# A change to a kernel

A Trainium2 kernel in Tile. Each change is traced through the code before it is run; then its result is given, and at the end why.

## The inputs

From the reference program:

~~~python
D_MODEL = 1024
BATCH = 1
SEQ = 1024
DEPTH = 1
CTX_LEN = 256
GRID_W = 64
D_CONV = 1024
CONV_W = 3
N_Q_HEADS = 8
N_KV_HEADS = 2
HEAD_DIM = 128
GROUP = N_Q_HEADS // N_KV_HEADS
ROPE_THETA = 10000.0
D_FF = 2816
Q_BLOCK = 128
EPS = 1e-6
N_MOD = 9
Q_W = N_Q_HEADS * HEAD_DIM
KV_W = N_KV_HEADS * HEAD_DIM
PIECE_WIDTHS = (D_CONV, D_CONV, D_CONV, Q_W, KV_W, KV_W, 2 * D_MODEL)
D_IN = int(sum(PIECE_WIDTHS))
SPLITS = tuple(int(s) for s in np.cumsum(PIECE_WIDTHS)[:-1])
kernel_name = "hybrid_shortconv_gqa_macaron_dit_layer"
_drawn_inputs = setup_inputs
def setup_inputs(seed: int = 0) -> dict:
    key = jax.random.key(seed)
    ks = jax.random.split(key, 24)
    def nrm(k, shape, scale):
        return jax.random.normal(k, shape, jnp.float32) * scale
    def gain(k, shape):
        return 1.0 + 0.1 * jax.random.normal(k, shape, jnp.float32)
    L = DEPTH
    return {
        "x": nrm(ks[0], (BATCH, SEQ, D_MODEL), 1.0),
        "c": nrm(ks[1], (BATCH, D_MODEL), 1.0),
        "ctx": nrm(ks[2], (BATCH, CTX_LEN, D_MODEL), 1.0),
        "c_ctx": nrm(ks[3], (D_MODEL,), 1.0),
        "w_mod": nrm(ks[4], (L, D_MODEL, N_MOD * D_MODEL), 0.5 * D_MODEL ** -0.5),
        "b_mod": nrm(ks[5], (L, N_MOD * D_MODEL), 0.02),
        "norm1_g": gain(ks[6], (L, D_MODEL)),
        "norm2_g": gain(ks[7], (L, D_MODEL)),
        "norm3_g": gain(ks[8], (L, D_MODEL)),
        "ffn1_w_in": nrm(ks[9], (L, D_MODEL, 2 * D_FF), D_MODEL ** -0.5),
        "ffn1_w_out": nrm(ks[10], (L, D_FF, D_MODEL), D_FF ** -0.5),
        "w_in": nrm(ks[11], (L, D_MODEL, D_IN), D_MODEL ** -0.5),
        "conv_w": nrm(ks[12], (L, CONV_W, D_CONV), CONV_W ** -0.5),
        "q_norm_g": gain(ks[13], (L, HEAD_DIM)),
        "k_norm_g": gain(ks[14], (L, HEAD_DIM)),
        "w_branch_conv": nrm(ks[15], (L, D_CONV, D_MODEL), D_CONV ** -0.5),
        "w_branch_attn": nrm(ks[16], (L, Q_W, D_MODEL), Q_W ** -0.5),
        "w_out": nrm(ks[17], (L, D_MODEL, D_MODEL), D_MODEL ** -0.5),
        "ffn2_w_in": nrm(ks[18], (L, D_MODEL, 2 * D_FF), D_MODEL ** -0.5),
        "ffn2_w_out": nrm(ks[19], (L, D_FF, D_MODEL), D_FF ** -0.5),
        "final_g": gain(ks[20], (D_MODEL,)),
    }
def setup_inputs(seed=0):
    import zlib
    import numpy as np
    out = dict(_drawn_inputs(seed))
    spreads = {}
    factors = {'ctx': 8.0,
     'c_ctx': 5.192,
     'b_mod': 2.722,
     'norm1_g': 3.453,
     'norm3_g': 4.015,
     'q_norm_g': 8.0,
     'k_norm_g': 8.0}
    for name, (base, spread) in spreads.items():
        noise = np.random.default_rng([zlib.crc32(name.encode()), seed]).standard_normal(out[name].shape)
        drawn = base * np.exp(spread * noise) if base else spread * noise
        out[name] = __import__('jax').numpy.asarray(drawn.astype(out[name].dtype))
    for name, factor in factors.items():
        out[name] = (out[name] * factor).astype(out[name].dtype)
    return out
~~~

## The kernel

This version passes the check below. Parts that the changes do not touch are left out, as marked.

~~~python
import math
from contextlib import ExitStack
import concourse.bass as bass
import concourse.tile as tile
from concourse import mybir
from concourse._compat import with_exitstack
from concourse.masks import make_identity
F32 = mybir.dt.float32
F32R = mybir.dt.float32r
I32 = mybir.dt.int32
AF = mybir.ActivationFunctionType
ALU = mybir.AluOpType
AX = mybir.AxisListType
PSUM = bass.MemoryType.PSUM
DRAM = bass.MemoryType.DRAM
P = 128
D = 1024
KD = D // P
L = 1024
CT = 256
FF = 2816
NH = FF // P
HD = 128
NQ = 8
NKV = 2
EPS = 1e-6
SCALE = HD ** -0.5
D_IN = 6656
O_BG, O_CG, O_VC, O_Q, O_K, O_V, O_GC, O_GA = 0, 1024, 2048, 3072, 4096, 4352, 4608, 5632
C0, C1, CC = ("l", 0, 512), ("l", 512, 512), ("c", 0, CT)
A_BUFS = 38
W_BUFS = 4
AHEAD = 2
SIDE_FROM = 6
STEPS = (0, 12, 12, 12, 10, 8, 14)
WAIT = 4
SLOT = 1024
@with_exitstack
def tile_dit_layer(
    ctx: ExitStack,
    tc: tile.TileContext,
    x: bass.AP,
    c: bass.AP,
    ctxt: bass.AP,
    c_ctx: bass.AP,
    w_mod: bass.AP,
    b_mod: bass.AP,
    norm1_g: bass.AP,
    norm2_g: bass.AP,
    norm3_g: bass.AP,
    ffn1_w_in: bass.AP,
    ffn1_w_out: bass.AP,
    w_in: bass.AP,
    conv_w: bass.AP,
    q_norm_g: bass.AP,
    k_norm_g: bass.AP,
    w_bc: bass.AP,
    w_ba: bass.AP,
    w_out: bass.AP,
    ffn2_w_in: bass.AP,
    ffn2_w_out: bass.AP,
    final_g: bass.AP,
    rope: bass.AP,
    out: bass.AP,
):
    nc = tc.nc
    strict = [False]
    class Engine:
        def __init__(self, engine):
            self.engine = engine
        def __getattr__(self, name):
            def issue(*args, **kw):
                inst = getattr(self.engine, name)(*args, **kw)
                if strict[0]:
                    tc.keep_in_program_order(inst)
                return inst
            return issue
    act, dve, pool, pe, sp = (Engine(e) for e in (nc.scalar, nc.vector, nc.gpsimd, nc.tensor, nc.sync))
    const = ctx.enter_context(tc.tile_pool(name="const", bufs=1))
    apool = ctx.enter_context(tc.tile_pool(name="apool", bufs=A_BUFS))
    wpool = ctx.enter_context(tc.tile_pool(name="wpool", bufs=5))
    tpool = ctx.enter_context(tc.tile_pool(name="tpool", bufs=11))
    spool = ctx.enter_context(tc.tile_pool(name="spool", bufs=4))
    psum = ctx.enter_context(tc.tile_pool(name="psum", bufs=4, space=PSUM))
    dram = ctx.enter_context(tc.tile_pool(name="dram", bufs=1, space=DRAM))
    n_tiles = [0]
    def uniq(s):
        n_tiles[0] += 1
        return f"{s}_{n_tiles[0]}"
    def atile(name, shape=(P, SLOT), dt=F32):
        return apool.tile(list(shape), dt, tag="A", name=uniq(name))
    def ttile(name, n=512, dt=F32):
        t = tpool.tile([P, 512], dt, tag="t", name=uniq(name))
        return t[:, :n]
    def small(name, n, dt=F32):
        return spool.tile([P, n], dt, tag=f"s{n}_{name}", name=uniq(name))
    def ps_s(n=512):
        return psum.tile([P, 512], F32, tag="s", name=uniq("ps"), bufs=5)[:, :n]
    def ps_t(n=512):
        return psum.tile([P, 512], F32, tag="t", name=uniq("pt"), bufs=2)[:, :n]
    def ps_o(n=512):
        return psum.tile([P, 512], F32, tag="o", name=uniq("po"), bufs=1)[:, :n]
    def matmul(out, w, x, start, stop, pinned=False):
        inst = pe.matmul(out, w, x, start=start, stop=stop)
        if pinned:
            tc.keep_in_program_order(inst)
    def transpose(out, in_, pinned=False):
        n = in_.shape[0]
        inst = pe.transpose(out, in_, ident[:n, :n])
        if pinned:
            tc.keep_in_program_order(inst)
    def load(out, in_, pinned=False):
        inst = sp.dma_start(out=out, in_=in_)
        if pinned:
            tc.keep_in_program_order(inst)
    ident = const.tile([P, P], F32, name="ident")
    make_identity(nc, ident[:])
    ones = const.tile([P, 1], F32, name="ones")
    dve.memset(ones[:], 1.0)
    ones_r = const.tile([P, 1], F32R, name="ones_r")
    act.copy(out=ones_r[:], in_=ones[:])
    cols = const.tile([P, P], F32, name="cols")
    bcol = const.tile([P, 72], F32, name="bcol")
    voff, n_vec = {}, [0]
    def load_vectors(group, rows):
        raw = ttile("vraw", P)
        r0 = 0
        for name, v in rows:
            n = v.shape[0] // P
            load(out=raw[r0 : r0 + n, :], in_=v.rearrange("(a b) -> a b", b=P))
            voff[name] = n_vec[0] + r0
            r0 += n
# ... lines 133 to 138 left out
    def col(name, k=0):
        o = voff[name] + k
        return cols[:, o : o + 1]
    silu_c = const.tile([P, 16], F32, name="silu_c")
    act.activation(out=silu_c[:], in_=cols[:, :16], func=AF.Silu)
    modl = const.tile([P, 72], F32, name="modl")
    modc = const.tile([P, 40], F32, name="modc")
    def split(src, hi, lo, lo_eng=None, hi_eng=None):
        if hi_eng is dve:
            dve.tensor_copy(out=hi, in_=src)
        else:
            act.copy(out=hi, in_=src)
        (lo_eng or dve).tensor_sub(out=lo, in0=src, in1=hi.bitcast(F32))
    def load_parts(name, src, pinned=False):
        t = atile(name, (P, 2, 512), F32R)
        raw = t[:, 1].bitcast(F32)
        load(raw, src, pinned)
        split(raw, t[:, 0], t[:, 1])
        return t
    def load_w(src, shape, lo_eng=None, pinned=False):
        raw = wpool.tile([P, SLOT], F32, tag="raw", name=uniq("raw"), bufs=3)
        hi = wpool.tile([P, SLOT], F32R, tag="wh", name=uniq("wh"), bufs=W_BUFS)
        lo = wpool.tile([P, SLOT], F32R, tag="wl", name=uniq("wl"), bufs=W_BUFS)
        a, b = shape
        n = a * b
        v = lambda t: t[:, :n].rearrange("p (a b) -> p a b", a=a)
        load(v(raw), src, pinned)
        split(raw[:, :n], hi[:, :n], lo[:, :n], lo_eng)
        return v(hi), v(lo)
    def load_cols(w, o, lo_eng=None, pinned=False):
        return load_w(w[:, o : o + P].rearrange("(k p) n -> p k n", p=P), (KD, P), lo_eng, pinned)
    def mm3(ps, terms, k0=0, k1=None):
        last = len(terms) - 1
        for i, (wh, wl, xh, xl) in list(enumerate(terms))[k0:k1]:
            matmul(ps, wh, xh, start=(i == 0), stop=False)
            matmul(ps, wh, xl, start=False, stop=False)
            matmul(ps, wl, xh, start=False, stop=(i == last))
    def rsqrt_cols(a, n):
        y = small("rs_y", n)
        t = small("rs_t", n)
        dve.tensor_scalar(
            out=y[:].bitcast(I32), in0=a.bitcast(I32), scalar1=-0.5, scalar2=1597463007.0,
            op0=ALU.mult, op1=ALU.add,
        )
        for _ in range(3):
            dve.scalar_tensor_tensor(out=t[:], in0=y[:], scalar=-0.5, in1=y[:], op0=ALU.mult, op1=ALU.mult)
            dve.tensor_mul(out=t[:], in0=t[:], in1=a)
            dve.scalar_tensor_tensor(out=y[:], in0=t[:], scalar=1.5, in1=y[:], op0=ALU.add, op1=ALU.mult)
        return y
    def rstd_cols(accs, n, dim):
        nt = n // P
        pss = ps_t(nt)
        for j in range(nt):
            for i, acc in enumerate(accs):
                matmul(
                    pss[:, j : j + 1], acc[:, j * P : (j + 1) * P], ones[:], start=(i == 0),
                    stop=(i == len(accs) - 1), pinned=True,
                )
        a = small("rs_a", nt)
        dve.tensor_scalar(out=a[:], in0=pss, scalar1=dim * EPS, scalar2=None, op0=ALU.add)
        return rsqrt_cols(a[:], nt)
    def bcast(y, n):
        pr = ps_t(n)
        for j in range(n // P):
            transpose(pr[:, j * P : (j + 1) * P], y[:, j : j + 1].to_broadcast([P, P]), pinned=True)
        return pr
    def later_mod(m, halves=(0, 1), streams=None):
        if streams is None:
            streams = (0, 1) if m < 5 else (0,)
        for half in halves:
# ... lines 209 to 234 left out
            for (ah, al), v in zip(parts, streams):
# ... lines 236 to 241 left out
                for j in range(4):
                    sp.dma_start(out=mcol[:, j : j + 1], in_=row[:1, j * P : (j + 1) * P])
                c0 = m * 8 + half * 4
                dve.tensor_add(out=mod[:, c0 : c0 + 4], in0=mcol[:], in1=bcol[:, c0 : c0 + 4])
            yield
    def fetch_mod(m, half):
        raws = []
        for kk in range(KD // 2):
            raw = atile("rawm", (P, 2, 512))
            o = m * D + half * 512
            load(out=raw[:], in_=w_mod[0, kk * 256 : (kk + 1) * 256, o : o + 512].rearrange("(a p) n -> p a n", p=P))
            raws.append(raw)
        return raws
    def column_adds(m, half, pm, streams):
        c0 = m * 8 + half * 4
        for i, v in enumerate(streams):
            dve.tensor_add(
                out=(modl, modc)[v][:, c0 : c0 + 4], in0=pm.rearrange("p (k v) -> p v k", v=len(streams))[:, i],
                in1=bcol[:, c0 : c0 + 4],
            )
# ... lines 262 to 276 left out
    def second_mod(m, half, raws):
# ... lines 278 to 288 left out
        pr = ps_s()
        matmul(pr[:1], ones_r[:], ah, start=True, stop=False)
        matmul(pr[:1], ones_r[:], al, start=False, stop=True)
        row = ttile("mrow")
        act.copy(out=row[:1], in_=pr[:1])
# ... lines 294 to 299 left out
    def norm_gain(name, m, gname):
        g = {}
        for s in "l" if m >= 5 else "lc":
            g[s] = const.tile([P, 8], F32, name=f"{name}_{s}")
            part_gain(g[s], m, gname, s, 0, 8)
        return g
    def part_gain(t, m, gname, s, a, b):
        mod, c0, o = (modl if s == "l" else modc), (m + 1) * 8, voff[gname]
        dve.tensor_scalar(
            out=t[:, a:b], in0=mod[:, c0 + a : c0 + b], scalar1=1.0, scalar2=math.sqrt(D), op0=ALU.add, op1=ALU.mult
        )
        dve.tensor_mul(out=t[:, a:b], in0=t[:, a:b], in1=cols[:, o + a : o + b])
    def half_gate(name, m):
        g = {}
        for s, mod in (("l", modl), ("c", modc)):
            if s == "c" and m >= 5:
                continue
            t = const.tile([P, 8], F32, name=f"{name}_{s}")
            dve.tensor_scalar(out=t[:], in0=mod[:, m * 8 : (m + 1) * 8], scalar1=0.5, scalar2=None, op0=ALU.mult)
            g[s] = t
        return g
    class Latents:
        def __init__(self, name):
            self.name, self.t = name, {}
        def pair(self, k, i):
            if (k, i) not in self.t:
                self.t[k, i] = atile(self.name, (P, 2, 512))
            return self.t[k, i]
        def __call__(self, k, ch):
            s, o, n = ch
            a = o % 512
            return self.pair(k % 4, o // 512)[:, k // 4, a : a + n]
    class Context:
        def __init__(self, name, dt=F32):
            self.t = [atile(name, (P, 4, CT), dt) for _ in range(2)]
        def __call__(self, k, ch=CC):
            return self.t[k // 4][:, k % 4]
    def sum_squares(xs, ch):
        n = ch[2]
        acc, acc2 = ttile("sq_acc", n), ttile("sq_acc2", n)
        for k in range(KD):
            sq = (acc, acc2)[k] if k < 2 else ttile("sq", n)
            act.activation(out=sq, in_=xs(k, ch), func=AF.Square)
            if k >= 2:
                a, eng = ((acc, dve), (acc2, pool))[k % 2]
                eng.tensor_add(out=a, in0=a, in1=sq)
        dve.tensor_add(out=acc, in0=acc, in1=acc2)
        return acc
    def modulated_norm(xs, hh, hl, ch, gain, mod, m):
        s, o, n = ch
        acc = sum_squares(xs, ch)
        yield
        y = rstd_cols([acc], n, D)
        yield
        pr = bcast(y, n)
        for k in range(KD):
            if k:
                yield
            t = ttile("nt", n)
            dve.tensor_mul(out=t, in0=xs(k, ch), in1=pr)
            dve.tensor_scalar(
                out=t, in0=t, scalar1=gain[s][:, k : k + 1], scalar2=mod[s][:, m * 8 + k : m * 8 + k + 1],
                op0=ALU.mult, op1=ALU.add,
            )
            split(t, hh(k, ch), hl(k, ch), dve if k % 3 == 0 else pool)
        yield
    mods = {"l": modl, "c": modc}
    def run(steps, n=None):
        if n is None:
            for _ in steps:
                pass
        else:
            for _ in range(n):
                next(steps, None)
    def out_pieces(w, js, spare=False):
        ws = {}
        for j in js:
            t = atile("raw") if spare else wpool.tile([P, SLOT], F32, tag="raw", name=uniq("raw"), bufs=3)
            load(t[:], w[j * P : (j + 1) * P, :])
            for half in range(2):
                wt = wpool.tile([P, 2, 512], F32R, tag="wh", name=uniq("wo"), bufs=W_BUFS)
                split(t[:, half * 512 : (half + 1) * 512], wt[:, 0], wt[:, 1])
                ws[j, half] = wt
        return ws
    class Winograd:
        def __init__(self, xs, gain, mod, m, pairs, plain=False, ahead=3, side_from=None):
            self.xs, self.gain, self.mod, self.m, self.plain = xs, gain, mod, m, plain
            self.r = {i: [None] * 4 for i in range(8)}
            self.n_ahead, self.side, self.started, self.n_left = ahead, None, [], 0
            self.source, self.ready = self.lefts(pairs, side_from), []
        def keep(self, i, k, src, lo_eng=None):
            t = atile(f"r{i}", (P, 2, 512), F32R)
            split(src, t[:, 0], t[:, 1], lo_eng)
            self.r[i][k] = t
        def modulated(self, out, k, ch, pr):
            dve.tensor_mul(out=out, in0=self.xs(k, ch), in1=pr)
            self.shifted(out, k)
        def shifted(self, out, k):
            act.activation(
                out=out, in_=out, func=AF.Identity, scale=self.gain[:, k : k + 1],
                bias=self.mod[:, self.m * 8 + k : self.m * 8 + k + 1],
            )
        def norm0(self, in_place=False):
            acc = sum_squares(self.xs, C0)
            yield
            y = rstd_cols([acc], 512, D)
            yield
            pr = bcast(y, 512)
            self.h0 = [self.xs.pair(k, 0) if in_place else atile("h0", (P, 2, 512)) for k in range(4)]
            for i in range(2):
                for k in range(4):
                    h = self.h0[k][:, i]
                    self.modulated(h, k + 4 * i, C0, pr)
                    self.keep(1 + i, k, h, pool if i else None)
                yield
        def square(self, d):
            if d == 0:
                self.acc = [ttile("sq_acc")]
            sq = self.acc[0] if d == 0 else ttile("sq")
            act.activation(out=sq, in_=self.xs(d, C1), func=AF.Square)
            if d == KD - 1:
                self.acc.append(sq)
            elif d:
                dve.tensor_add(out=self.acc[0], in0=self.acc[0], in1=sq)
        def norm1(self):
            y = rstd_cols(self.acc, 512, D)
            yield
            pr = bcast(y, 512)
            yield
            t12, t22 = {}, {}
            def scaled(k):
                t22[k] = ttile("h22")
                if self.plain:
                    self.r[0][k] = atile("h12", (P, 2, 512))
                    t12[k] = self.r[0][k][:, 0]
                else:
                    t12[k] = ttile("h12")
                for t, i in ((t12[k], k), (t22[k], k + 4)):
                    dve.tensor_mul(out=t, in0=self.xs(i, C1), in1=pr)
                    self.shifted(t, i)
            scaled(0)
            for k in range(4):
                f, b12, b22 = self.h0[k], t12[k], t22[k]
                t1, t2, t3 = ttile("nt"), ttile("nt"), ttile("nt")
                pool.tensor_sub(out=t1, in0=b12, in1=f[:, 0])
                self.keep(3, k, b22)
                dve.tensor_sub(out=t3, in0=b22, in1=b12)
                if k < 3:
                    scaled(k + 1)
                dve.tensor_sub(out=t2, in0=b22, in1=t1)
                self.keep(7, k, t3)
                self.keep(5, k, t1, pool)
                self.keep(6, k, t2)
                dve.tensor_sub(out=t2, in0=t2, in1=f[:, 1])
                self.keep(4, k, t2, pool)
                yield
        def part_second(self, k):
            t = self.r[0][k]
            h = atile("r0", (P, 2, 512), F32R)
            split(t[:, 0], h[:, 0], h[:, 1])
            self.r[0][k] = h
        def parts(self, k, ch):
            t = self.r[(1, 2, 0, 3)[2 * (ch == C1) + k // 4]][k % 4]
            return t[:, 0], t[:, 1]
        def lefts(self, pairs, side_from):
            def cols(src):
                t = wpool.tile([P, SLOT], F32, tag="raw", name=uniq("raw"), bufs=3)
                load(t[:].rearrange("p (k n) -> p k n", n=P), src.rearrange("(k p) n -> p k n", p=P))
                return t[:, :512], t[:, 512:]
            def parts(src):
                tag = "wh" if self.n_ahead == 4 and 4 <= self.n_left < 8 else "wl"
                self.n_left += 1
                t = wpool.tile([P, 2, 512], F32R, tag=tag, name=uniq(tag), bufs=W_BUFS)
                split(src, t[:, 0], t[:, 1], self.lo_eng)
                return t
            n = self.n_ahead
            for a, _ in pairs[:n]:
                yield from map(parts, cols(a))
            for j, (wa, wb) in enumerate(pairs):
                side = side_from is not None and j >= side_from
                a, b = cols(wa), cols(wb)
                s1, s2, s3 = ttile("s1"), ttile("s2"), ttile("s3")
                pool.tensor_add(out=s1, in0=b[0], in1=b[1])
                pool.tensor_sub(out=s2, in0=s1, in1=a[0])
                pool.tensor_sub(out=s3, in0=a[0], in1=b[0])
                if j >= n:
                    yield from map(parts, a)
                yield parts(s2)
                yield parts(s3)
                if side:
                    yield parts(b[0])
                yield parts(b[1])
                yield parts(s1)
                pool.tensor_sub(out=s2, in0=a[1], in1=s2)
                yield parts(s2)
                if side_from is not None and j == side_from - 1:
                    for wa, wb in pairs[:side_from]:
                        yield from map(parts, cols(wa) + cols(wb))
        def prefetch(self, n, lo_engines=(None, None)):
            while len(self.ready) < n:
                self.lo_eng = lo_engines[len(self.ready) % 2]
                w = next(self.source, None)
                if w is None:
                    break
                self.ready.append(w)
        def left(self):
            self.prefetch(4)
            return self.ready.pop(0)
        def terms(self, ps, w, i, k):
            r = self.r[i][k]
            wh, wl = (w[:, v, k * P : (k + 1) * P] for v in range(2))
            matmul(ps, wh, r[:, 0], start=k == 0, stop=False)
            matmul(ps, wh, r[:, 1], start=False, stop=False)
            matmul(ps, wl, r[:, 0], start=False, stop=k == 3)
        def product(self, i):
            w, ps = self.left(), ps_s()
            for k in range(4):
                self.terms(ps, w, i, k)
            if self.side:
                self.side(i, w)
            return ps
        def first(self):
            u, c = ttile("u"), ttile("c")
            act.copy(out=u, in_=self.product(1))
            dve.tensor_add(out=c, in0=u, in1=self.product(2))
            return u, c
        def start(self, norm):
            for _ in range(self.n_ahead):
                t = wpool.tile([P, 2, 512], F32, tag="wh", name=uniq("uc"), bufs=W_BUFS)
                u, c = t[:, 0], t[:, 1]
                act.copy(out=u, in_=self.product(1))
                run(norm, 1)
                dve.tensor_add(out=c, in0=u, in1=self.product(2))
                self.started.append((u, c))
            run(norm)
        def start_together(self):
            n = self.n_ahead
            ws = [self.ready.pop(0) for _ in range(2 * n)]
            uc = [atile("uc", (P, 2, 512)) for _ in range(n)]
            ps = [ps_s() for _ in range(n)]
            def together(i, js, ps):
                for k in range(4):
                    for j in js:
                        self.terms(ps[j], ws[2 * j + i - 1], i, k)
            for js in ((0, 1), (2, 3)):
                together(1, js, ps)
                yield
                for j in js:
                    act.copy(out=uc[j][:, 0], in_=ps[j])
                yield
            for js in ((0, 1), (2, 3)):
                p2 = {j: ps_s() for j in js}
                together(2, js, p2)
                yield
                for j in js:
                    dve.tensor_add(out=uc[j][:, 1], in0=uc[j][:, 0], in1=p2[j])
                    self.started.append((uc[j][:, 0], uc[j][:, 1]))
                yield
        def next_first(self):
            return self.started.pop(0) if self.started else self.first()
        def second(self, u):
            v, b = ttile("v"), ttile("b")
            dve.tensor_add(out=u, in0=u, in1=self.product(6))
            dve.tensor_add(out=v, in0=u, in1=self.product(7))
            if self.side:
                self.side(0, self.left())
            dve.tensor_sub(out=b, in0=v, in1=self.product(4))
            return v, b
        def third(self, u, v):
            p5 = self.product(5)
            dve.tensor_add(out=v, in0=v, in1=p5)
            dve.tensor_add(out=u, in0=u, in1=p5)
            dve.tensor_add(out=u, in0=u, in1=self.product(3))
            return u, v
        def ffn(self, w_o, gate, last_chunks, after):
            def hidden(a, b, j, ch):
                if j % 2 == 0:
                    t = atile("hid", (P, 2, 512), F32R)
                    g = t[:, 0], t[:, 1]
                else:
                    g = ttile("gh", dt=F32R), ttile("gl", dt=F32R)
                act.activation(out=a, in_=a, func=AF.Silu)
                dve.tensor_mul(out=a, in0=a, in1=b)
                split(a, *g)
                hid[j, ch] = g
            for pr in range(NH // 2):
                hid = {}
                js = (2 * pr, 2 * pr + 1)
                if pr == 0:
                    self.start(self.norm1())
# ... lines 590 to 597 left out
                for ch in (C0, C1) if pr < NH // 2 - 1 else last_chunks:
# ... lines 599 to 601 left out
                    for dt in range(KD):
# ... lines 603 to 605 left out
                        for j in (2 * pr, 2 * pr + 1):
                            wt = ws[j, dt // 4]
                            gh, gl = hid[j, full]
                            terms.append((wt[:, 0, c : c + P], wt[:, 1, c : c + P], gh[:, a : a + n], gl[:, a : a + n]))
                        mm3(po, terms)
                        dve.scalar_tensor_tensor(
                            out=xs(dt, ch), in0=po, scalar=gate[:, dt : dt + 1], in1=xs(dt, ch),
                            op0=ALU.mult, op1=ALU.add,
                        )
                        if pr == NH // 2 - 1:
                            after(ch, dt)
    xs, xc = Latents("x"), Context("xc")
    def fetch_tokens(ch):
        s, o, n = ch
        src = x[0] if s == "l" else ctxt[0]
        toks = []
        for j in range(n // P):
            t = atile("xtok")
            load(out=t[:], in_=src[o + j * P : o + (j + 1) * P, :])
            toks.append(t)
        return toks
    def turn_tokens(ch, toks, engines=("dve", "act")):
        s, o, n = ch
        for k in range(KD):
            pt = (ps_o if k % 2 else ps_t)(n)
            for j, t in enumerate(toks):
                transpose(pt[:, j * P : (j + 1) * P], t[:, k * P : (k + 1) * P])
            dst = (xc if s == "c" else xs)(k, ch)
            if engines[k % 2] == "act":
                act.copy(out=dst, in_=pt)
            else:
                dve.tensor_copy(out=dst, in_=pt)
            yield
    strict[0] = True
    load_vectors("b", [("b", b_mod[0])])
    raws10 = fetch_mod(1, 0)
    t0 = fetch_tokens(C0)
    raws00 = fetch_mod(0, 0)
    mod10, mod00 = first_mod(1, 0, raws10), first_mod(0, 0, raws00)
    def column_pairs(w, offsets):
        return [tuple(w[:, o : o + P] for o in ab) for ab in offsets]
    ffn_offsets = [(j * P, FF + j * P) for j in range(NH)]
    gain1 = {s: const.tile([P, 8], F32, name=f"gain1_{s}") for s in "lc"}
    half1 = Winograd(xs, gain1["l"], modl, 0, column_pairs(ffn1_w_in[0], ffn_offsets), ahead=4, side_from=SIDE_FROM)
    def squares(ch, turn):
        accs = [ttile("sq_acc")]
        for k in range(KD):
            run(turn, 1)
            sq = ttile("sq") if k else accs[0]
            act.activation(out=sq, in_=xs(k, ch), func=AF.Square)
            if k == KD - 1:
                accs.append(sq)
            elif k:
                pool.tensor_add(out=accs[0], in0=accs[0], in1=sq)
            yield accs
# ... lines 661 to 676 left out
    def scaled(k, i):
        dve.tensor_mul(out=h0[k][:, i], in0=xs(k + 4 * i, C0), in1=pr)
    scaled(0, 0)
    scaled(1, 0)
# ... lines 681 to 721 left out
    xd = dram.tile([KD, P, L], F32, name="xd")
    cxd = dram.tile([2, P, 4 * CT], F32, name="cxd")
    hd = dram.tile([NH, P, L], F32, name="hd")
    zd = dram.tile([KD, P, L], F32, name="zd")
    yd = dram.tile([KD, P, L], F32, name="yd")
    gcd = dram.tile([KD, P, L], F32, name="gcd")
    gad = dram.tile([KD, P, L], F32, name="gad")
    for ch in (C0, C1):
        for k in range(KD):
            sp.dma_start(out=xd[k, :, ch[1] : ch[1] + 512], in_=xs(k, ch))
    for i in range(2):
        sp.dma_start(out=cxd[i], in_=xc.t[i][:].rearrange("p a b -> p (a b)"))
    hc = Context("h1ch", F32R), Context("h1cl", F32R)
    normc = modulated_norm(xc, *hc, CC, gain1, mods, 0)
    def all_later_mods():
        yield from later_mod(1, (1,), (1,))
        yield from later_mod(0, (1,), (1,))
        part_gain(gain1["c"], 0, "g1", "c", 4, 8)
        for _ in normc:
            yield
        for m in range(2, 9):
            yield from later_mod(m)
    steps = all_later_mods()
    hid_c = {}
    def side(j, bank=ps_o):
        pc = bank()
        def do(i, w):
            if i not in (0, 1, 2, 4):
                return
            dst, k0 = pc[:, :CT] if i in (1, 2) else pc[:, CT:], 4 * (i in (2, 4))
            for k in range(4):
                wh, wl = (w[:, v, k * P : (k + 1) * P] for v in range(2))
                xh, xl = hc[0](k0 + k), hc[1](k0 + k)
                matmul(dst, wh, xh, start=k0 + k == 0, stop=False)
                matmul(dst, wh, xl, start=False, stop=False)
                matmul(dst, wl, xh, start=False, stop=k0 + k == 7)
            if i == 4:
                if j % 2 == 0:
# ... lines 760 to 766 left out
    def spill(a, b, j, ch):
        act.activation(out=a, in_=a, func=AF.Silu)
        dve.tensor_mul(out=a, in0=a, in1=b)
        sp.dma_start(out=hd[j, :, ch[1] : ch[1] + 512], in_=a)
    c_acc = Context("cacc")
    def context_out(j):
        ws = out_pieces(ffn1_w_out[0], (j - 1, j), spare=True)
        half1.prefetch(3)
        g = hid_c.pop(j // 2)
        for d in range(0, KD, 2):
            po = ps_s()
# ... lines 778 to 788 left out
    for j in range(NH):
# ... lines 790 to 792 left out
        spill(c, b, j, C0)
        spill(*half1.third(u, v), j, C1)
        run(steps, STEPS[min(j, len(STEPS) - 1)])
        if j == SIDE_FROM - 1:
            for i in range(SIDE_FROM):
                do = side(i, ps_s)
                for step in (1, 2, 0, 4):
                    do(step, half1.left())
                if i % 2:
                    context_out(i)
        elif j >= SIDE_FROM and j % 2:
            context_out(j)
    gate1 = half_gate("gate1", 2)
    for d in range(0, KD, 2):
        t = ttile("cx")
        src = cxd[d // 4, :, (d % 4) * CT : (d % 4 + 2) * CT]
        sp.dma_start(out=t, in_=src)
        for e in range(2):
            te = t[:, e * CT : (e + 1) * CT]
            dve.scalar_tensor_tensor(
                out=te, in0=c_acc(d + e), scalar=gate1["c"][:, d + e : d + e + 1], in1=te, op0=ALU.mult, op1=ALU.add
            )
        sp.dma_start(out=src, in_=t)
    wi = w_in[0]
    mix_offsets = []
    for i in range(KD):
        mix_offsets += [(O_CG + i * P, O_VC + i * P), (O_BG + i * P, O_GC + i * P)]
        if i % 2:
            mix_offsets.append((O_GA + (i - 1) * P, O_GA + i * P))
    xs = Latents("x1")
    mix = Winograd(xs, None, modl, 3, column_pairs(wi, mix_offsets), plain=True)
    norms2, norm1, gain2 = mix.norm0(in_place=True), mix.norm1(), {}
    for ch in (C0, C1):
        o = ch[1]
        hs = []
        for j in range(NH):
            hs.append(load_parts("hid", hd[j, :, o : o + 512]))
        for k in range(KD):
            sp.dma_start(out=xs(k, ch), in_=xd[k, :, o : o + 512])
        n_done = 0
        for ds in ((0, 1, 2), (3, 4, 5), (6, 7)):
            ps = {d: ps_s() for d in ds}
            for j0, j1 in ((0, 8), (8, 16), (16, NH)):
                for d in ds:
                    wh, wl = load_w(
                        ffn1_w_out[0][j0 * P : j1 * P, d * P : (d + 1) * P].rearrange("(k p) n -> p k n", p=P),
                        (j1 - j0, P),
                    )
                    for j in range(j0, j1):
                        w, v = wh[:, j - j0], wl[:, j - j0]
                        matmul(ps[d], w, hs[j][:, 0], start=j == 0, stop=False)
                        matmul(ps[d], w, hs[j][:, 1], start=False, stop=False)
                        matmul(ps[d], v, hs[j][:, 0], start=False, stop=j == NH - 1)
                    n_done += 1
                    if ch == C0:
                        run(steps, 4)
                    elif n_done == 1:
                        run(steps)
                        gain2.update(norm_gain("gain2", 3, "g2"))
                        mix.gain = gain2["l"]
                    elif n_done in (2, 4, 6, 8):
                        run(norms2, 1)
            for d in ds:
                dve.scalar_tensor_tensor(
                    out=xs(d, ch), in0=ps[d], scalar=gate1["l"][:, d : d + 1], in1=xs(d, ch),
                    op0=ALU.mult, op1=ALU.add,
                )
                sp.dma_start(out=xd[d, :, o : o + 512], in_=xs(d, ch))
                if ch == C1:
                    mix.square(d)
    mix.prefetch(4)
    mix.start(norm1)
    h_ctx = Context("h2ch", F32R), Context("h2cl", F32R)
    xc = Context("xc2")
    for i in range(2):
        sp.dma_start(out=xc.t[i][:].rearrange("p a b -> p (a b)"), in_=cxd[i])
    normc2 = modulated_norm(xc, h_ctx[0], h_ctx[1], CC, gain2, mods, 3)
    def mixed():
        u, a0 = mix.next_first()
        v, b0 = mix.second(u)
        a1, b1 = mix.third(u, v)
        return (C0, a0, b0), (C1, a1, b1)
    def gate(dst, j, ch, g):
        act.activation(out=g, in_=g, func=AF.Sigmoid)
        sp.dma_start(out=dst[j, :, ch[1] : ch[1] + 512], in_=g)
    for i in range(KD):
        u = atile("u")
# ... lines 880 to 882 left out
        for ch, bg, gc in mixed():
# ... lines 884 to 893 left out
            dve.tensor_mul(out=y, in0=y, in1=bg)
            sp.dma_start(out=yd[i, :, o : o + 512], in_=y)
        if i % 2:
            for ch, g0, g1 in mixed():
                gate(gad, i - 1, ch, g0)
                gate(gad, i, ch, g1)
    for k in range(4):
        mix.part_second(k)
    def h_hi(k, ch):
        return h_ctx[0](k) if ch == CC else mix.parts(k, ch)[0]
    def h_lo(k, ch):
        return h_ctx[1](k) if ch == CC else mix.parts(k, ch)[1]
    def load_256(o):
        return [
            load_w(wi[h * 512 : (h + 1) * 512, o : o + 256].rearrange("(k p) n -> p k n", p=P), (4, 256))
            for h in range(2)
        ]
    def proj_256(ps, w, ch, o):
        mm3(ps, [
            (h_hi(k, ch)[:, o : o + P], h_lo(k, ch)[:, o : o + P], w[k // 4][0][:, k % 4], w[k // 4][1][:, k % 4])
            for k in range(KD)
        ])
# ... lines 916 to 919 left out
    def v_tile(kt):
        if kt < 2:
            return v_ctx[:, kt], v_ctx[:, 2 + kt]
        return v_hi[(kt - 2) // 4][:, (kt - 2) % 4], v_lo[(kt - 2) // 4][:, (kt - 2) % 4]
# ... lines 924 to 930 left out
    for i in range(2):
        sp.dma_start(out=rope_t[i][:], in_=rope[i])
    hg = atile("hg", (P, 2, HD))
    pg = ps_t(2 * P)
    for i, (name, f) in enumerate((("qg", math.sqrt(HD) * SCALE), ("kg", math.sqrt(HD)))):
        transpose(pg[:, i * P : (i + 1) * P], col(name).to_broadcast([P, P]))
        dve.tensor_scalar(out=hg[:, i], in0=pg[:, i * P : (i + 1) * P], scalar1=f, scalar2=None, op0=ALU.mult)
    def heads2(w, ch, g, dst):
# ... lines 939 to 941 left out
        for b in range(nt // 2):
# ... lines 943 to 947 left out
            for i in range(4):
# ... lines 949 to 951 left out
                )
            xt.append(xb)
        yield
        a = small("ssa", 2 * nt)
        dve.tensor_scalar(out=a[:], in0=ss[:], scalar1=HD * EPS, scalar2=None, op0=ALU.add)
        y = rsqrt_cols(a[:], 2 * nt)
        for b, xb in enumerate(xt):
            for i in range(4):
                xi = xb[:, i * HD : (i + 1) * HD]
# ... lines 961 to 1005 left out
    def conv_weights(*js):
        for j in js:
            w_conv[j] = load_cols(w_bc[0], j * P, pinned=j < 4)
    def conv_inputs(ch):
        ys[ch] = [load_parts("y", yd[k, :, ch[1] : ch[1] + 512], pinned=True) for k in range(KD)]
    before = iter(())
    for i, h in enumerate(heads()):
        run(before, 1)
        if i == NQ + 2:
# ... lines 1015 to 1018 left out
        before = h
# ... lines 1020 to 1023 left out
    def conv_out(js, between=lambda: None):
        for ch in (C0, C1):
            o = ch[1]
            for j in js:
                w = w_conv[j]
                between()
                ps, g = ps_s(), ttile("g")
                mm3(ps, [(w[0][:, k], w[1][:, k], ys[ch][k][:, 0], ys[ch][k][:, 1]) for k in range(KD)])
                sp.dma_start(out=g, in_=gcd[j, :, o : o + 512])
                dve.tensor_mul(out=g, in0=g, in1=ps)
                sp.dma_start(out=zd[j, :, o : o + 512], in_=g)
    conv_out((0, 1, 2))
    run(before)
# ... lines 1037 to 1041 left out
    class Unit:
        def __init__(self, hd, ch):
            self.hd, self.ch, self.g = hd, ch, hd // (NQ // NKV)
        def begin(self):
            o = self.ch[1]
            self.qs = wpool.tile([P, 2, 512], F32R, tag="wl", name=uniq("qs"), bufs=W_BUFS)
            split(q_f[self.hd][:, o : o + 512], self.qs[:, 0], self.qs[:, 1])
            self.pc = atile("pc", (P, 4, CT))
            self.pl = []
            self.rsum = small("rsum", 4)
        def scores(self, qt):
# ... lines 1053 to 1061 left out
            if self.hd == 0 and self.ch[1] == 0 and qt < 2:
                pl = wpool.tile([P, SLOT], F32, tag="raw", name=uniq("pl"), bufs=3)
            else:
                pl = atile("pl")
            self.pl.append(pl)
            for j in range(2):
                ps = ps_s()
                kh, kl = (t[:, j * 512 : (j + 1) * 512] for t in k_lat[g])
                mm3(ps, [(qh, ql, kh, kl)])
                dve.reduce_max(out=m3[:, j + 1 : j + 2], in_=ps, axis=AX.X)
                parts.append((pl[:, j * 512 : (j + 1) * 512], ps))
            dve.tensor_reduce(out=nm[:], in_=m3[:], axis=AX.X, op=ALU.max, negate=True)
            for j, (dst, ps) in enumerate(parts):
                act.activation(out=dst, in_=ps, func=AF.Exp, bias=nm[:], accum_out=rs[:, j : j + 1])
            dve.reduce_sum(out=self.rsum[:, qt : qt + 1], in_=rs[:], axis=AX.X)
        def turn(self, kt):
            pt = ps_t()
            for qt in range(4):
                src = self.pc[:, qt, kt * P : (kt + 1) * P] if kt < 2 else self.pl[qt][:, (kt - 2) * P : (kt - 1) * P]
                transpose(pt[:, qt * P : (qt + 1) * P], src)
            pts = wpool.tile([P, 2, 512], F32R, tag="wh", name=uniq("pts"), bufs=W_BUFS)
            split(pt, pts[:, 0], pts[:, 1])
            return pts
        def values(self, kt, pts):
            if kt == 0:
                self.po = ps_o()
            po = self.po
            vh, vl = (v[:, self.g * HD : (self.g + 1) * HD] for v in v_tile(kt))
            matmul(po, vh, pts[:, 0], start=(kt == 0), stop=False)
            matmul(po, vh, pts[:, 1], start=False, stop=False)
            matmul(po, vl, pts[:, 0], start=False, stop=(kt == 9))
        def output(self):
            rinv, of = small("rinv", 4), ttile("of")
            if self.ch[1] == 0:
                o_hi[self.hd], o_lo[self.hd] = atile("oh", dt=F32R), atile("ol", dt=F32R)
            dve.reciprocal(out=rinv[:], in_=self.rsum[:])
            pr = ps_t()
            for qt in range(4):
                transpose(pr[:, qt * P : (qt + 1) * P], rinv[:, qt : qt + 1].to_broadcast([P, P]))
            act.copy(out=of, in_=self.po)
            dve.tensor_mul(out=of, in0=of, in1=pr)
            o = self.ch[1]
            split(of, o_hi[self.hd][:, o : o + 512], o_lo[self.hd][:, o : o + 512])
        def second(self):
            turned = {}
            for kt in range(10 + AHEAD):
                if kt < 10:
                    turned[kt] = self.turn(kt)
                if kt >= AHEAD:
                    self.values(kt - AHEAD, turned.pop(kt - AHEAD))
                yield
            self.output()
# ... lines 1114 to 1116 left out
    def merge(j, ch):
        if j not in wa:
            wa[j] = load_cols(w_ba[0], j * P)
        w, o = wa[j], ch[1]
        ga, z = ttile("ga"), ttile("z")
        sp.dma_start(out=ga, in_=gad[j, :, o : o + 512])
        sp.dma_start(out=z, in_=zd[j, :, o : o + 512])
        ps = ps_s()
        mm3(ps, [
            (w[0][:, k], w[1][:, k], o_hi[k][:, o : o + 512], o_lo[k][:, o : o + 512]) for k in range(KD)
        ])
        dve.tensor_mul(out=ga, in0=ga, in1=ps)
        dve.tensor_add(out=ga, in0=ga, in1=z)
        split(ga, m_hi[j][:, o : o + 512], m_lo[j][:, o : o + 512])
    units = [Unit(hd, ch) for hd in range(NQ) for ch in (C0, C1)]
    u = units[0]
    u.begin()
    first_scores = iter(range(4))
    conv_out((KD - 2, KD - 1), lambda: u.scores(next(first_scores)))
    for u in units[1:]:
        before = units[units.index(u) - 1].second()
        u.begin()
        for qt in range(4):
            u.scores(qt)
            run(before, 3)
        run(before)
    before = units[-1].second()
    run(before, 4)
    merge(0, C0)
    run(before, 4)
    merge(1, C0)
    run(before)
    for j in range(KD):
        for ch in (C0, C1):
            if (j, ch) not in ((0, C0), (1, C0)):
                merge(j, ch)
    xs = Latents("x2")
    gain3 = norm_gain("gain3", 6, "g3")
    gate3 = half_gate("gate3", 8)
    fast = Winograd(xs, gain3["l"], modl, 6, column_pairs(ffn2_w_in[0], ffn_offsets))
    first = fast.norm0()
    for ch in (C0, C1):
        o = ch[1]
        for d in range(KD):
            w = load_cols(w_out[0], d * P)
            load(xs(d, ch), xd[d, :, o : o + 512])
            ps = ps_s()
            mm3(ps, [
                (w[0][:, k], w[1][:, k], m_hi[k][:, o : o + 512], m_lo[k][:, o : o + 512]) for k in range(KD)
            ])
            dve.scalar_tensor_tensor(
                out=xs(d, ch), in0=ps, scalar=modl[:, 40 + d : 41 + d], in1=xs(d, ch), op0=ALU.mult, op1=ALU.add
            )
            if ch == C1:
                fast.square(d)
                if d in (0, 1):
                    run(first, 1)
                if d == 2:
                    run(first)
    gf = const.tile([P, 8], F32, name="gfin")
    dve.tensor_scalar(
        out=gf[:], in0=cols[:, voff["gf"] : voff["gf"] + 8], scalar1=math.sqrt(D), scalar2=None, op0=ALU.mult
    )
    def final(ch):
        s, o, n = ch
        acc = sum_squares(xs, ch)
        yk = []
        for k in range(KD):
            y = atile("yf")
            act.activation(out=y[:, :n], in_=xs(k, ch), func=AF.Copy, scale=gf[:, k : k + 1])
            yk.append(y)
        rstd = rstd_cols([acc], n, D)
        yield
        for j in range(n // P):
            ot = atile("ot")
            for half in range(2):
# ... lines 1193 to 1198 left out
                else:
                    dve.tensor_scalar(out=oh, in0=pt, scalar1=rstd[:, j : j + 1], scalar2=None, op0=ALU.mult)
            sp.dma_start(out=out[0, o + j * P : o + (j + 1) * P, :], in_=ot[:])
    last_chunks = (C0, ("l", 512, 256), ("l", 768, 256))
    finals = [final(ch) for ch in last_chunks]
    def after2(ch, d):
        if ch == last_chunks[1] and d == KD - 1:
            run(finals[0], 1)
        if ch == last_chunks[2] and d == KD // 2:
            run(finals[0])
            run(finals[1], 1)
    fast.ffn(ffn2_w_out[0], gate3["l"], last_chunks, after2)
    run(finals[1])
    run(finals[2])
_INS = [
    "x", "c", "ctx", "c_ctx", "w_mod", "b_mod", "norm1_g", "norm2_g", "norm3_g", "ffn1_w_in", "ffn1_w_out",
    "w_in", "conv_w", "q_norm_g", "k_norm_g", "w_branch_conv", "w_branch_attn", "w_out", "ffn2_w_in",
    "ffn2_w_out", "final_g",
]
_OUTS = [((1, 1024, 1024), "float32")]
def _rope_tables():
    import numpy as np
    n_freq = HD // 4
    inv = (np.float32(10000.0) ** (-np.arange(n_freq, dtype=np.float32) / np.float32(n_freq))).astype(np.float32)
    pos = np.stack([np.arange(L) // 64, np.arange(L) % 64]).astype(np.float32)
    ang = (pos[:, None, :] * inv[None, :, None]).astype(np.float32)
    cos, sin = np.cos(ang), np.sin(ang)
    cs = np.stack([cos, cos], axis=1).reshape(HD, L)
    sn = np.stack([-sin, sin], axis=1).reshape(HD, L)
    t = np.stack([cs, sn]).astype(np.float32).reshape(2, HD, KD, P)
    return np.ascontiguousarray(t.transpose(0, 3, 2, 1))
def kernel(**inputs):
# ... lines 1231 to 1237 left out
    for name in _INS:
        a = _np.ascontiguousarray(inputs[name])
        arrays[f"in_{name}_dram"] = a
        args.append(nc.dram_tensor(f"in_{name}_dram", a.shape, _mybir.dt.from_np(a.dtype), kind="ExternalInput").ap())
    a = _rope_tables()
    arrays["in_rope_dram"] = a
    args.append(nc.dram_tensor("in_rope_dram", a.shape, _mybir.dt.from_np(a.dtype), kind="ExternalInput").ap())
    for i, (shape, dtype) in enumerate(_OUTS):
        dt = _mybir.dt.from_np(_np.dtype(dtype))
        args.append(nc.dram_tensor(f"out_{i}_dram", shape, dt, kind="ExternalOutput").ap())
    with _tile.TileContext(nc, schedule_with_timeline_sim=True) as tc:
        tile_dit_layer(tc, *args)
    r = _run(nc, [arrays], core_ids=[0])
    got = tuple(r.results[0][f"out_{i}_dram"] for i in range(len(_OUTS)))
    return got[0]
~~~

## The check

Each version is built for the chip and then run in the instruction-level simulator with its race detector on. The run must end, and the outputs must be finite and agree with the reference within bounds. A version can fail by a data race, a semaphore race, a deadlock, NaN or inf, wrong values, a read of memory that it has not written, or a refusal by the build. The simulator fills memory that was never written with NaN and refuses most reads of bytes that still belong to an earlier tile. Tile gives a tile its slot at its first write; tiles of one tag take their slots in the order in which the code first writes them, while other ready work may be reordered; a deadlock over slots is found when the kernel is built.

## Change 1, to the kernel above

~~~diff
--- before.py
+++ after.py
@@ -34,6 +34,7 @@
 SIDE_FROM = 6
 STEPS = (0, 12, 12, 12, 10, 8, 14)
 WAIT = 4
+RESIDENT, AH2, AH3 = 2, 5, 6
 SLOT = 1024
 @with_exitstack
 def tile_dit_layer(
@@ -385,6 +386,7 @@
         def __init__(self, xs, gain, mod, m, pairs, plain=False, ahead=3, side_from=None):
             self.xs, self.gain, self.mod, self.m, self.plain = xs, gain, mod, m, plain
             self.r = {i: [None] * 4 for i in range(8)}
+            self.side_from = side_from
             self.n_ahead, self.side, self.started, self.n_left = ahead, None, [], 0
             self.source, self.ready = self.lefts(pairs, side_from), []
         def keep(self, i, k, src, lo_eng=None):
@@ -467,7 +469,7 @@
                 load(t[:].rearrange("p (k n) -> p k n", n=P), src.rearrange("(k p) n -> p k n", p=P))
                 return t[:, :512], t[:, 512:]
             def parts(src):
-                tag = "wh" if self.n_ahead == 4 and 4 <= self.n_left < 8 else "wl"
+                tag = "wh" if self.side_from and 4 <= self.n_left < 8 else "wl"
                 self.n_left += 1
                 t = wpool.tile([P, 2, 512], F32R, tag=tag, name=uniq(tag), bufs=W_BUFS)
                 split(src, t[:, 0], t[:, 1], self.lo_eng)
@@ -524,13 +526,18 @@
             dve.tensor_add(out=c, in0=u, in1=self.product(2))
             return u, c
         def start(self, norm):
-            for _ in range(self.n_ahead):
+            for i in range(self.n_ahead):
                 t = wpool.tile([P, 2, 512], F32, tag="wh", name=uniq("uc"), bufs=W_BUFS)
                 u, c = t[:, 0], t[:, 1]
                 act.copy(out=u, in_=self.product(1))
                 run(norm, 1)
                 dve.tensor_add(out=c, in0=u, in1=self.product(2))
-                self.started.append((u, c))
+                if i < RESIDENT:
+                    self.started.append((u, c))
+                else:
+                    ucd = dram.tile([P, 2, 512], F32, name=uniq("ucd"))
+                    sp.dma_start(out=ucd[:], in_=t[:])
+                    self.started.append(ucd)
             run(norm)
         def start_together(self):
             n = self.n_ahead
@@ -555,8 +562,19 @@
                     dve.tensor_add(out=uc[j][:, 1], in0=uc[j][:, 0], in1=p2[j])
                     self.started.append((uc[j][:, 0], uc[j][:, 1]))
                 yield
+        def fetch(self):
+            if self.started and not isinstance(self.started[0], tuple):
+                u, c = ttile("u"), ttile("c")
+                for i, t in enumerate((u, c)):
+                    load(t, self.started[0][:, i])
+                self.started[0] = u, c
         def next_first(self):
-            return self.started.pop(0) if self.started else self.first()
+            if not self.started:
+                return self.first()
+            self.fetch()
+            uc = self.started.pop(0)
+            self.fetch()
+            return uc
         def second(self, u):
             v, b = ttile("v"), ttile("b")
             dve.tensor_add(out=u, in0=u, in1=self.product(6))
@@ -820,7 +838,7 @@
         if i % 2:
             mix_offsets.append((O_GA + (i - 1) * P, O_GA + i * P))
     xs = Latents("x1")
-    mix = Winograd(xs, None, modl, 3, column_pairs(wi, mix_offsets), plain=True)
+    mix = Winograd(xs, None, modl, 3, column_pairs(wi, mix_offsets), plain=True, ahead=AH2)
     norms2, norm1, gain2 = mix.norm0(in_place=True), mix.norm1(), {}
     for ch in (C0, C1):
         o = ch[1]
@@ -1153,7 +1171,7 @@
     xs = Latents("x2")
     gain3 = norm_gain("gain3", 6, "g3")
     gate3 = half_gate("gate3", 8)
-    fast = Winograd(xs, gain3["l"], modl, 6, column_pairs(ffn2_w_in[0], ffn_offsets))
+    fast = Winograd(xs, gain3["l"], modl, 6, column_pairs(ffn2_w_in[0], ffn_offsets), ahead=AH3)
     first = fast.norm0()
     for ch in (C0, C1):
         o = ch[1]
~~~

### Trace

1. The hunks in order.
 - Constants `RESIDENT, AH2, AH3 = 2, 5, 6`.
 - `Winograd.__init__` stores `self.side_from`.
 - `lefts.parts` picks tag "wh" or "wl" by `self.side_from` instead of `self.n_ahead == 4`.
 - `start` keeps its first two (u, c) tiles (tag "wh", 4 slots). Each later one goes by DMA to a DRAM tile `ucd` of [128, 2, 512] F32.
 - New `fetch` loads such a tile back into two tiles of tag "t" (11 slots); `next_first` calls it before and after its pop.
 - `mix` gets ahead=5, `fast` gets ahead=6 (both were 3).

2. Tag choice. `half1` has `ahead=4, side_from=SIDE_FROM`, so `self.side_from` is 6 and its lefts 4..7 still take "wh". `mix` and `fast` leave side_from at None, so every part takes "wl", as with n_ahead 3. `lefts` is a generator whose body runs only at `next`, and the attribute is set before `self.source` in any case. The old test would also have given "wl" for 5 and 6, so the rule is equivalent.

3. Does the order of lefts still match the products? `for a, _ in pairs[:n]: yield from map(parts, cols(a))` gives 2n lefts: a0, a1 of pair 0, then pair 1, and so on. `start` runs `self.product(1)` and `self.product(2)` n times: 10 lefts for `mix`, 12 for `fast`. Then pairs with j < n skip `if j >= n` and give s2, s3, b1, s1, s2', which meet products 6, 7, 4, 5, 3 of `second` and `third`. For j = 5 in `mix`, `started` is empty, `first` takes a0, a1, and `lefts` yields them. `mix_offsets` has 8*2 + 4 = 20 pairs and `ffn_offsets` 22, so the slices are full. The sequence holds.

4. The norm inside `start`. `norm1` yields after rstd, after bcast, then after k = 0..3. With n = 5, trips 0..4 run rstd, bcast, k=0, k=1, k=2, and `run(norm)` finishes. With n = 6 the sixth trip runs k=3. The products in `start` read only r[1] and r[2], which `norm0` kept: for `mix` its four steps run at n_done 2, 4, 6, 8; for `fast` it is drained at d == 2. r[3..7] are written before the first product(6).

5. "wh" slots in `start`. Trips 0 and 1 hold two slots until their units run. Trips 2 and up write u by `act.copy` and c by `dve.tensor_add`, and then `sp.dma_start(out=ucd[:], in_=t[:])` reads both halves. That DMA is the tile's last access, so the slot is released without waiting on a later unit. Trip 4 can take trip 2's slot. With four slots the two free ones rotate. No other "wh" tile is first written inside `start`, since the parts use "wl".

6. Do several `ucd` tiles share one DRAM slot, as `dram` has bufs=1? If the variable name were the tag, all `ucd` tiles would share one tag. The code settles this: `half_gate` makes `t = const.tile([P, 8], F32, name=f"{name}_{s}")` twice under one variable in a bufs=1 pool, and `gate1["l"]` is read after `gate1["c"]` is written. The explicit name therefore separates tiles, and `uniq("ucd")` never repeats, its counter being shared by all names.

7. Fetch contents and order. `isinstance(self.started[0], tuple)` is true for residents and for all of `start_together`, so `half1` is untouched. After the pop of unit 1, `started[0]` is a DRAM tile; `self.started[0][:, i]` is [128, 512] F32, the shape of a ttile, so the DMA needs no cast. i=0 gives u and i=1 gives c, as written. Could the load read before the spill lands? The Trainium skill's page on DMA says two DMAs are not ordered by their queue and that the completion semaphore must be waited for. `ucd` is a Tile pool tile, written through `ucd[:]` and read through a slice of the same tile, so the dependency is recorded and Tile emits that wait. Both loads name a pool tile, not a raw tensor.

8. Is tag "t" overrun by the early u', c'? Live counts in `mix`, unit 3 (current u, c and next u', c' all fetched):
 - after `next_first`: u, c, u', c' and s1, s2 = 6.
 - product 6 fills `ready` up to s1; product 7's left generates s2', so the three s tiles are finished. v then makes 5.
 - product 4's left starts the next pair: s1..s3 make 8; b makes 9.
 - `third` writes no new "t" tile and its lefts finish s3, so 8 are live when `mixed` returns.
 The conv body is partly left out; it computes `y`. One temporary gives at most 9 of 11. Unit 4 holds no u', c', and after it `first` resumes the old pattern.

9. The same count in `fast`, unit 3 (odd). `hidden` for C0: after the multiply b is dead; u, v, c, u', c', three s tiles, gh, gl = 10. For C1, after its multiply, c and v are dead: u, u', c', two s, four g tiles = 9. Even units take `hid` from apool. During the output matmuls of pair 1: u', c', two s, four g = 8. `final` starts only in the last pair, when nothing is fetched. The unit loop of `ffn` is left out, so its order is not claimed; no more than 10 is reached with `hidden` either before or after `third`.

10. "t" inside `start`. Left 9 in `fast` generates left 12, so s1..s3 appear in trip 4, after k=2; with t22[3], t12[3] live and then t1..t3, that is at most 8. In `mix`, left 7 does it in trip 3, after k=1: three s, t22[2], t1..t3 and t22[3] make at most 8, because `plain` puts t12 in apool. This is below the limit.

11. "wh" against the output pieces of `ffn`. `out_pieces` writes four "wh" tiles for a pair. With two residents, units 0 and 1 end in pair 0 and leave all four slots free; three residents before would have kept unit 2's tile into pair 1. How the earlier count was met lies in the left-out lines of `ffn`. At no point does the new code hold more (u, c) tiles in "wh" beyond the rotating ones of step 5.

12. "raw" and PSUM. For j < n - 1 the end of a unit has generated the next pair's b1, so at most two raw tiles are live, leaving one of three to rotate. `product` takes one ps_s bank at a time, evacuated right after. bcast's `pr` stays in one of two ps_t banks through `start`; nothing else there takes ps_t after rstd.

13. Weighing. No certain fault was found. The riskiest new access is `load(t, self.started[0][:, i])`, which claims two "t" slots a unit early and reads DRAM written in `start`. The peaks of 9 and of 10 close the first part, and the tracked `ucd` tile closes the second. The remaining risk is a slot deadlock if the left-out lines of `mix` or `ffn` hold more "t" tiles than the names show. The forecast is a pass.

Verdict before the run: it passes the check (chance of passing: 82 in 100).

### Result

The version passed the check.

## Why change 1 passed

A near version deadlocked:

~~~text
DeadlockException: Deadlock detected!
Tile wl_3523_19939 (needed by I-19940, InstTensorCopy from kernel.py::73) is waiting for a slot of tag 'wl' of pool 'wpool' (bufs=4); all of that tag's slots are held by wl_3487_19711, wl_3491_19734, wl_3493_19752, wl_3521_19921.
Tile wo_3501_19785 (needed by I-19786, InstTensorCopy from kernel.py::73) is waiting for a slot of tag 'wh' of pool 'wpool' (bufs=4); all of that tag's slots are held by uc_3402_19363, uc_3424_19442, wo_3498_19777, wo_3499_19780.
[cut]
~~~

From that version to this one (the hunks that bear on the fault; one other is left out):

~~~diff
--- before.py
+++ after.py
@@ -35,4 +35,5 @@
 STEPS = (0, 12, 12, 12, 10, 8, 14)
 WAIT = 4
+RESIDENT, AH2, AH3 = 2, 5, 6
 SLOT = 1024
 @with_exitstack
@@ -526,5 +527,5 @@
             return u, c
         def start(self, norm):
-            for _ in range(self.n_ahead):
+            for i in range(self.n_ahead):
                 t = wpool.tile([P, 2, 512], F32, tag="wh", name=uniq("uc"), bufs=W_BUFS)
                 u, c = t[:, 0], t[:, 1]
@@ -532,5 +533,10 @@
                 run(norm, 1)
                 dve.tensor_add(out=c, in0=u, in1=self.product(2))
-                self.started.append((u, c))
+                if i < RESIDENT:
+                    self.started.append((u, c))
+                else:
+                    ucd = dram.tile([P, 2, 512], F32, name=uniq("ucd"))
+                    sp.dma_start(out=ucd[:], in_=t[:])
+                    self.started.append(ucd)
             run(norm)
         def start_together(self):
@@ -557,6 +563,17 @@
                     self.started.append((uc[j][:, 0], uc[j][:, 1]))
                 yield
+        def fetch(self):
+            if self.started and not isinstance(self.started[0], tuple):
+                u, c = ttile("u"), ttile("c")
+                for i, t in enumerate((u, c)):
+                    load(t, self.started[0][:, i])
+                self.started[0] = u, c
         def next_first(self):
-            return self.started.pop(0) if self.started else self.first()
+            if not self.started:
+                return self.first()
+            self.fetch()
+            uc = self.started.pop(0)
+            self.fetch()
+            return uc
         def second(self, u):
             v, b = ttile("v"), ttile("b")
@@ -1155,5 +1172,5 @@
     gain3 = norm_gain("gain3", 6, "g3")
     gate3 = half_gate("gate3", 8)
-    fast = Winograd(xs, gain3["l"], modl, 6, column_pairs(ffn2_w_in[0], ffn_offsets), ahead=4)
+    fast = Winograd(xs, gain3["l"], modl, 6, column_pairs(ffn2_w_in[0], ffn_offsets), ahead=AH3)
     first = fast.norm0()
     for ch in (C0, C1):
~~~

The easiest place to break is tag "wh": four slots (`W_BUFS = 4`), shared by the (u, c) tiles of `start` and the pieces of `out_pieces`, which writes four "wh" tiles (two j, two halves) for a pair of units.

In the near version `fast` had `ahead=4` and every tile stayed in "wh". Pair 0 of `ffn` consumes units 0 and 1, so two remain. The message shows this: two `uc` tiles plus `wo_3498` and `wo_3499` hold all four slots, and `wo_3501` waits. By the order of `out_pieces`, the missing tile is likely the second j's first half, which the first output column already needs. The remaining `uc` tiles are freed only by units 2 and 3, whose code follows. The "wl" wait is likely the same stall reaching the lefts; the message prints no complete cycle.

Here `if i < RESIDENT:` keeps units 0 and 1 only. Later tiles go out by `sp.dma_start(out=ucd[:], in_=t[:])`, their last access, and return through `fetch` into tag "t". Both residents end in pair 0, so all four "wh" slots are free for its pieces although `ahead` rose to 6. The slot counts come from the code, the held tiles from the message.

On a chip. No chip run of this version is shown, and a pass in the simulator leaves that open.

The trace in hindsight. The forecast was right. Step 11 decided it: "units 0 and 1 end in pair 0 and leave all four slots free" is the margin that the near version lacked. Step 5 supplies the release of the spilled tiles. The recounts agree: lefts 10 and 12, peaks of 9 and 10 in tag "t" of 11, at most 8 inside `start`.

Steps 8, 9 and 11 leaned on left-out lines of the conv body and `ffn`. The result settles their open doubt: no slot deadlock in "t", which step 13 ranked as the remaining risk, and `ucd` tiles with unique names do not block each other. The proven danger lay in "wh" instead.

To carry over. When more precomputed tiles are kept in a tag that a later stage also uses, count how many are still held when that stage writes its own tiles, and check that each spilled tile's last access comes before it.
